# Rework of the opening modulation products: wider weight loads, two column pairs per PSUM bank, and a new schedule that weaves them into the first FFN columns

A Trainium2 kernel in Tile, reviewed for correctness before it was run.

## The reference

~~~python
import math
import jax, jax.numpy as jnp
from jax import lax
import numpy as np
D_MODEL = 2048
BATCH = 1
SEQ = 256
DEPTH = 1
GRID_W = 64
CTX_LEN = 256
N_MOD = 9
D_FF = 5504
A_HEADS = 8
A_HEAD_DIM = 128
A_DIM = A_HEADS * A_HEAD_DIM
A_CHUNK = 128
ROWS_PER_CHUNK = A_CHUNK // GRID_W
SSD_HEADS = 16
SSD_HEAD_DIM = 64
SSD_DIM = SSD_HEADS * SSD_HEAD_DIM
SSD_GROUPS = 2
SSD_HPG = SSD_HEADS // SSD_GROUPS
SSD_STATE = 128
SSD_CHUNK = 128
CONV_W = 5
XBC_DIM = SSD_DIM + 2 * SSD_GROUPS * SSD_STATE
MIX_DIM = A_DIM + SSD_DIM
IN_COLS = 2 * A_DIM + SSD_DIM + XBC_DIM + 2 * SSD_HEADS
EPS = 1e-6
kernel_name = 'hybrid_gmlp_ssd_macaron_prefix_block'
def _rms_norm(x, g):
    xf = x.astype(jnp.float32)
    y = xf * lax.rsqrt(jnp.mean(xf * xf, axis=-1, keepdims=True) + EPS)
    return (y * g.astype(jnp.float32)).astype(x.dtype)
def _layer_norm(x, g, b):
    xf = x.astype(jnp.float32)
    mu = jnp.mean(xf, axis=-1, keepdims=True)
    xc = xf - mu
    y = xc * lax.rsqrt(jnp.mean(xc * xc, axis=-1, keepdims=True) + EPS)
    return (y * g.astype(jnp.float32) + b.astype(jnp.float32)).astype(x.dtype)
def _modulate(h, shift, scale):
    return h * (1.0 + scale) + shift
def _half_ffn(x, mod, k, g, w_gate, w_up, w_down):
    h = _modulate(_rms_norm(x, g), mod[:, :, 3 * k], mod[:, :, 3 * k + 1])
    f = (jax.nn.silu(h @ w_gate) * (h @ w_up)) @ w_down
    return x + 0.5 * mod[:, :, 3 * k + 2] * f
def _dwconv_centred(x, w, b):
    ch = x.shape[-1]
    y = lax.conv_general_dilated(x, w[:, None, :].astype(x.dtype), window_strides=(1,),
                                 padding=[(CONV_W // 2, CONV_W // 2)],
                                 dimension_numbers=('NWC', 'WIO', 'NWC'),
                                 feature_group_count=ch)
    return y + b
def _chunk_mlp(u, v, n_chunks, g, beta, w_s, b_s):
    bsz = u.shape[0]
    v = _layer_norm(jax.nn.gelu(v, approximate=False), g, beta)
    vc = v.reshape(bsz, n_chunks, A_CHUNK, A_HEADS, A_HEAD_DIM)
    s = jnp.einsum('hqk,bckhd->bcqhd', w_s, vc) + b_s.T[:, :, None]
    return jax.nn.gelu(u, approximate=False) * s.reshape(bsz, n_chunks * A_CHUNK, A_DIM)
def _ssd_direction(xs, dt, A, Bm, Cm, h0, with_output):
    bsz, l, _, _ = xs.shape
    nc = l // SSD_CHUNK
    xdt = (xs * dt[..., None]).reshape(bsz, nc, SSD_CHUNK, SSD_GROUPS, SSD_HPG, SSD_HEAD_DIM)
    a_cum = jnp.cumsum((dt * A).reshape(bsz, nc, SSD_CHUNK, SSD_GROUPS, SSD_HPG), axis=2)
    Bc = Bm.reshape(bsz, nc, SSD_CHUNK, SSD_GROUPS, SSD_STATE)
    to_end = jnp.exp(a_cum[:, :, -1:] - a_cum)
    chunk_states = jnp.einsum('bcqgn,bcqgjp->bcgjpn', Bc, xdt * to_end[..., None])
    chunk_decay = jnp.exp(a_cum[:, :, -1])
    def step(h, inp):
        s, d = inp
        return d[..., None, None] * h + s, h
    final, prev = lax.scan(step, h0, (jnp.moveaxis(chunk_states, 1, 0),
                                      jnp.moveaxis(chunk_decay, 1, 0)))
    if not with_output:
        return None, final
    Cc = Cm.reshape(bsz, nc, SSD_CHUNK, SSD_GROUPS, SSD_STATE)
    cb = jnp.einsum('bcqgn,bckgn->bcgqk', Cc, Bc)
    seg = a_cum[:, :, :, None] - a_cum[:, :, None]
    mask = jnp.tril(jnp.ones((SSD_CHUNK, SSD_CHUNK), dtype=bool))[:, :, None, None]
    decay = jnp.where(mask, jnp.exp(jnp.where(mask, seg, 0.0)), 0.0)
    y_diag = jnp.einsum('bcgqk,bcqkgj,bckgjp->bcqgjp', cb, decay, xdt)
    y_off = jnp.einsum('bcqgn,cbgjpn->bcqgjp', Cc, prev) * jnp.exp(a_cum)[..., None]
    return (y_diag + y_off).reshape(bsz, l, SSD_HEADS, SSD_HEAD_DIM), final
def _flip(t):
    return jnp.flip(t, axis=1)
def _mixer(p, n_chunks, h0_f, h0_b, with_output, conv_w, conv_b, dt_bias, a_log, d_skip,
           ssd_norm_g, gmlp_norm_g, gmlp_norm_b, gmlp_w_s, gmlp_b_s, w_out):
    bsz, l, _ = p.shape
    o1 = 2 * A_DIM
    o2 = o1 + SSD_DIM
    o3 = o2 + XBC_DIM
    xbc = jax.nn.silu(_dwconv_centred(p[..., o2:o3], conv_w, conv_b)).astype(jnp.float32)
    xs = xbc[..., :SSD_DIM].reshape(bsz, l, SSD_HEADS, SSD_HEAD_DIM)
    gn = SSD_GROUPS * SSD_STATE
    Bm = xbc[..., SSD_DIM:SSD_DIM + gn].reshape(bsz, l, SSD_GROUPS, SSD_STATE)
    Cm = xbc[..., SSD_DIM + gn:].reshape(bsz, l, SSD_GROUPS, SSD_STATE)
    dt = jax.nn.softplus(p[..., o3:].astype(jnp.float32).reshape(bsz, l, 2, SSD_HEADS)
                         + dt_bias.astype(jnp.float32))
    A = -jnp.exp(a_log.astype(jnp.float32))
    y_f, fin_f = _ssd_direction(xs, dt[:, :, 0], A[0], Bm, Cm, h0_f, with_output)
    y_b, fin_b = _ssd_direction(_flip(xs), _flip(dt[:, :, 1]), A[1], _flip(Bm), _flip(Cm),
                                h0_b, with_output)
    if not with_output:
        return None, fin_f, fin_b
    y = (y_f + _flip(y_b) + d_skip.astype(jnp.float32)[:, None] * xs).reshape(bsz, l, SSD_DIM)
    yz = (y * jax.nn.silu(p[..., o1:o2].astype(jnp.float32))).reshape(bsz, l, SSD_GROUPS, -1)
    yz = yz * lax.rsqrt(jnp.mean(yz * yz, axis=-1, keepdims=True) + EPS)
    ssd_out = (yz.reshape(bsz, l, SSD_DIM) * ssd_norm_g.astype(jnp.float32)).astype(p.dtype)
    a_out = _chunk_mlp(p[..., :A_DIM], p[..., A_DIM:o1], n_chunks, gmlp_norm_g, gmlp_norm_b,
                       gmlp_w_s, gmlp_b_s)
    out = jnp.concatenate([a_out, ssd_out], axis=-1) @ w_out
    return out, fin_f, fin_b
def setup_inputs(seed: int = 0) -> dict:
    key = jax.random.key(seed)
    ks = jax.random.split(key, 32)
    def nrm(k, shape, scale):
        return jax.random.normal(k, shape, jnp.float32) * scale
    def gain(k, shape):
        return 1.0 + 0.02 * jax.random.normal(k, shape, jnp.float32)
    dt0 = jnp.exp(jax.random.uniform(ks[16], (DEPTH, 2, SSD_HEADS), jnp.float32,
                                     minval=math.log(1e-3), maxval=math.log(1e-1)))
    return {
        'x': nrm(ks[0], (BATCH, SEQ, D_MODEL), 1.0),
        'c': nrm(ks[1], (BATCH, D_MODEL), 1.0),
        'ctx': nrm(ks[2], (BATCH, CTX_LEN, D_MODEL), 1.0),
        'c_ctx': nrm(ks[3], (D_MODEL,), 1.0),
        'w_mod': nrm(ks[4], (DEPTH, D_MODEL, N_MOD * D_MODEL), 0.5 * D_MODEL ** -0.5),
        'b_mod': nrm(ks[5], (DEPTH, N_MOD * D_MODEL), 0.02),
        'norm_ffn1': gain(ks[6], (DEPTH, D_MODEL)),
        'ffn1_w_gate': nrm(ks[7], (DEPTH, D_MODEL, D_FF), D_MODEL ** -0.5),
        'ffn1_w_up': nrm(ks[8], (DEPTH, D_MODEL, D_FF), D_MODEL ** -0.5),
        'ffn1_w_down': nrm(ks[9], (DEPTH, D_FF, D_MODEL), D_FF ** -0.5),
        'norm_mix': gain(ks[10], (DEPTH, D_MODEL)),
        'w_in': nrm(ks[11], (DEPTH, D_MODEL, IN_COLS), D_MODEL ** -0.5),
        'conv_w': nrm(ks[12], (DEPTH, CONV_W, XBC_DIM), CONV_W ** -0.5),
        'conv_b': nrm(ks[13], (DEPTH, XBC_DIM), 0.02),
        'dt_bias': dt0 + jnp.log(-jnp.expm1(-dt0)),
        'a_log': jnp.log(jax.random.uniform(ks[14], (DEPTH, 2, SSD_HEADS), jnp.float32,
                                            minval=1.0, maxval=16.0)),
        'd_skip': gain(ks[15], (DEPTH, SSD_HEADS)),
        'ssd_norm_g': gain(ks[17], (DEPTH, SSD_DIM)),
        'gmlp_norm_g': gain(ks[18], (DEPTH, A_DIM)),
        'gmlp_norm_b': nrm(ks[19], (DEPTH, A_DIM), 0.02),
        'gmlp_w_s': nrm(ks[20], (DEPTH, A_HEADS, A_CHUNK, A_CHUNK), A_CHUNK ** -0.5),
        'gmlp_b_s': gain(ks[21], (DEPTH, A_HEADS, A_CHUNK)),
        'w_out': nrm(ks[22], (DEPTH, MIX_DIM, D_MODEL), MIX_DIM ** -0.5),
        'norm_ffn2': gain(ks[23], (DEPTH, D_MODEL)),
        'ffn2_w_gate': nrm(ks[24], (DEPTH, D_MODEL, D_FF), D_MODEL ** -0.5),
        'ffn2_w_up': nrm(ks[25], (DEPTH, D_MODEL, D_FF), D_MODEL ** -0.5),
        'ffn2_w_down': nrm(ks[26], (DEPTH, D_FF, D_MODEL), D_FF ** -0.5),
        'norm_final': gain(ks[27], (D_MODEL,)),
    }
def reference(x, c, ctx, c_ctx, w_mod, b_mod, norm_ffn1, ffn1_w_gate, ffn1_w_up, ffn1_w_down,
              norm_mix, w_in, conv_w, conv_b, dt_bias, a_log, d_skip, ssd_norm_g,
              gmlp_norm_g, gmlp_norm_b, gmlp_w_s, gmlp_b_s, w_out, norm_ffn2, ffn2_w_gate,
              ffn2_w_up, ffn2_w_down, norm_final):
    bsz = x.shape[0]
    rows = x.shape[1] // GRID_W
    lat_chunks = rows // ROWS_PER_CHUNK
    ctx_chunks = ctx.shape[1] // A_CHUNK
    h0 = jnp.zeros((bsz, SSD_GROUPS, SSD_HPG, SSD_HEAD_DIM, SSD_STATE), jnp.float32)
    for i in range(DEPTH):
        last = i == DEPTH - 1
        mod_x = (jax.nn.silu(c) @ w_mod[i] + b_mod[i]).reshape(bsz, 1, N_MOD, D_MODEL)
        mod_c = (jax.nn.silu(c_ctx) @ w_mod[i] + b_mod[i]).reshape(1, 1, N_MOD, D_MODEL)
        x = _half_ffn(x, mod_x, 0, norm_ffn1[i], ffn1_w_gate[i], ffn1_w_up[i], ffn1_w_down[i])
        ctx = _half_ffn(ctx, mod_c, 0, norm_ffn1[i], ffn1_w_gate[i], ffn1_w_up[i], ffn1_w_down[i])
        px = _modulate(_rms_norm(x, norm_mix[i]), mod_x[:, :, 3], mod_x[:, :, 4]) @ w_in[i]
        pc = _modulate(_rms_norm(ctx, norm_mix[i]), mod_c[:, :, 3], mod_c[:, :, 4]) @ w_in[i]
        mp = (conv_w[i], conv_b[i], dt_bias[i], a_log[i], d_skip[i], ssd_norm_g[i],
              gmlp_norm_g[i], gmlp_norm_b[i], gmlp_w_s[i], gmlp_b_s[i], w_out[i])
        out_c, h_f, h_b = _mixer(pc, ctx_chunks, h0, h0, not last, *mp)
        out_x, _, _ = _mixer(px, lat_chunks, h_f, h_b, True, *mp)
        x = x + mod_x[:, :, 5] * out_x
        x = _half_ffn(x, mod_x, 2, norm_ffn2[i], ffn2_w_gate[i], ffn2_w_up[i], ffn2_w_down[i])
        if not last:
            ctx = ctx + mod_c[:, :, 5] * out_c
            ctx = _half_ffn(ctx, mod_c, 2, norm_ffn2[i], ffn2_w_gate[i], ffn2_w_up[i],
                            ffn2_w_down[i])
    return _rms_norm(x, norm_final)
_first_inputs = setup_inputs
def setup_inputs(seed=0):
    import zlib
    import numpy as np
    out = dict(_first_inputs(seed))
    spreads = {}
    factors = {'ctx': 13.524,
     'c_ctx': 13.584,
     'norm_ffn1': 8.0,
     'norm_mix': 6.882,
     'conv_b': 64.0,
     'd_skip': 64.0,
     'ssd_norm_g': 64.0,
     'gmlp_norm_g': 34.701,
     'gmlp_norm_b': 34.075,
     'gmlp_b_s': 33.622,
     'norm_ffn2': 36.162,
     'norm_final': 7.904,
     'a_log': 3.441}
    for name, (base, spread) in spreads.items():
        noise = np.random.default_rng([zlib.crc32(name.encode()), seed]).standard_normal(out[name].shape)
        drawn = base * np.exp(spread * noise) if base else spread * noise
        out[name] = __import__('jax').numpy.asarray(drawn.astype(out[name].dtype))
    for name, factor in factors.items():
        out[name] = (out[name] * factor).astype(out[name].dtype)
    return out
_narrow_inputs = setup_inputs
def setup_inputs(seed=0):
    out = dict(_narrow_inputs(seed))
    wider = {'d_skip': 12.0,
     'ssd_norm_g': 10.13,
     'gmlp_norm_g': 3.43,
     'gmlp_norm_b': 3.42,
     'gmlp_b_s': 3.44,
     'norm_final': 3.11}
    for name, times in wider.items():
        mean = out[name].mean()
        out[name] = (mean + times * (out[name] - mean)).astype(out[name].dtype)
    return out
_drawn_inputs = setup_inputs
def setup_inputs(seed=0):
    import zlib
    import numpy as np
    out = dict(_drawn_inputs(seed))
    spreads = {}
    factors = {'d_skip': 64.0}
    for name, (base, spread) in spreads.items():
        noise = np.random.default_rng([zlib.crc32(name.encode()), seed]).standard_normal(out[name].shape)
        drawn = base * np.exp(spread * noise) if base else spread * noise
        out[name] = __import__('jax').numpy.asarray(drawn.astype(out[name].dtype))
    for name, factor in factors.items():
        out[name] = (out[name] * factor).astype(out[name].dtype)
    return out
~~~

## The kernel before

This version passed the check below.

Parts that the change does not touch are left out, as marked.

~~~python
from collections import deque
from contextlib import ExitStack
import concourse.bass as bass
import concourse.tile as tile
from concourse import mybir
from concourse.masks import make_identity
from concourse._compat import with_exitstack
F32 = mybir.dt.float32
F32R = mybir.dt.float32r
AF = mybir.ActivationFunctionType
ALU = mybir.AluOpType
PSUM = bass.MemoryType.PSUM
P = 128
D = 2048
KT = D // P
KP = KT // 2
DFF = 5504
FT = DFF // P
TX = 256
T = 512
A_DIM = 1024
SSD = 1024
NH = 16
EPS = 1e-6
# ... lines 25 to 27 left out
NSLOT = 70
@with_exitstack
def tile_block(ctx: ExitStack, tc: tile.TileContext, a, out: bass.AP):
    nc = tc.nc
    cp = ctx.enter_context(tc.tile_pool(name="cp", bufs=1))
    sp = ctx.enter_context(tc.tile_pool(name="sp", bufs=NSLOT))
    rp = ctx.enter_context(tc.tile_pool(name="rp", bufs=7))
    wp = ctx.enter_context(tc.tile_pool(name="wp", bufs=3))
    gp = ctx.enter_context(tc.tile_pool(name="gp", bufs=4, space=PSUM))
    dp = ctx.enter_context(tc.tile_pool(name="dp", bufs=2, space=PSUM))
    mp = ctx.enter_context(tc.tile_pool(name="mp", bufs=2, space=PSUM))
# ... lines 39 to 42 left out
    def slot(shape, dt=F32, n="s"):
        return sp.tile(shape, dt, tag="slot", name=uid(n))
    def const(shape, n, dt=F32):
        return cp.tile(shape, dt, tag=n, name=n)
    def small(t, src):
        nc.gpsimd.dma_start(t, src)
    def raw(shape, src):
        t = rp.tile(shape, F32, tag="raw", name=uid("raw"))
        nc.sync.dma_start(t, src)
        return t
    def split(src, shape):
        hi = wp.tile(shape, F32R, tag="hi", name=uid("hi"))
        lo = wp.tile(shape, F32R, tag="lo", name=uid("lo"))
        a = nc.scalar.copy(hi, src)
        b = nc.vector.tensor_tensor(lo, src, hi.bitcast(F32), op=ALU.subtract)
        if pinned[0]:
            pinned[0] -= 1
            tc.keep_in_program_order(a)
            tc.keep_in_program_order(b)
        return hi, lo
    pinned = [0]
    def loaded(shape, src):
        return lambda: split(raw(shape, src), shape)
    def loaded1(w, k0, nk, c0, n):
        def f():
            return parts_of(raw([P, nk, n], krows(w, k0, nk, c0, n)), nk, n)
        return f
    def parts_of(wr, nk, n):
# ... lines 71 to 82 left out
    def bank():
        return gp.tile([P, 512], F32, tag="gu", name=uid("gu"))
    def dbank():
        return dp.tile([P, 512], F32, tag="dn", name=uid("dn"))
    def mbank():
        return mp.tile([P, 512], F32, tag="mi", name=uid("mi"))
    def mm3(ps, w, x, first, last):
        wh, wl = w
        xh, xl = x
        nc.tensor.matmul(ps, lhsT=wh, rhs=xh, start=first, stop=False)
        nc.tensor.matmul(ps, lhsT=wh, rhs=xl, start=False, stop=False)
        nc.tensor.matmul(ps, lhsT=wl, rhs=xh, start=False, stop=last)
    def krows(w, k0, nk, c0, n):
        return w[k0 * P:(k0 + nk) * P, c0:c0 + n].rearrange("(k p) n -> p k n", p=P)
    tt = nc.vector.tensor_tensor
    stt = nc.vector.scalar_tensor_tensor
# ... lines 99 to 106 left out
    small(dsk, a["d_skip"].partition_broadcast(P))
    cv = const([P, 2, KT], "cv")
    nc.sync.dma_start(cv[:, 0, :], a["c"].rearrange("b (p j) -> (b p) j", j=KT))
    nc.sync.dma_start(cv[:, 1, :], a["c_ctx"].rearrange("(p j) -> p j", j=KT))
    v1 = slot([P, P], n="v1")
    v2 = slot([P, P], n="v2")
# ... lines 113 to 115 left out
    vectors = []
    for n, k in (("norm_ffn1", 16), ("norm_mix", 16), ("norm_ffn2", 16), ("conv_b", 12)):
        vectors.append((v1[n1:n1 + k, :], a[n].rearrange("o (r q) -> (o r) q", q=P)))
        off[n] = n1
# ... lines 120 to 128 left out
    for q in range(4):
        for i in range(4):
            t = slot([P, 512], n="xin")
            src = (a["x"] if i < 2 else a["ctx"])[0]
            nc.sync.dma_start(t, src[(i % 2) * P:(i % 2 + 1) * P, q * 512:(q + 1) * 512])
            xin[i, q] = t
            if q and vectors and i % 2:
                nc.sync.dma_start(*vectors.pop(0))
    for dst, src in vectors:
        nc.sync.dma_start(dst, src)
    ident = const([P, P], "ident")
    make_identity(nc, ident)
# ... lines 141 to 143 left out
    nc.gpsimd.tensor_copy(ones_r, ones)
    sc = const([P, KT, 32], "sc")
    nc.gpsimd.memset(sc, 0.0)
    act(sc[:, :, 0:2].rearrange("p j v -> p v j"), cv, AF.Silu)
    def mask(n, step, mult, op):
        m = const([P, P], n)
# ... lines 150 to 154 left out
    LE = mask("LE", 1, -1, ALU.is_ge)
    LT = mask("LT", 1, -1, ALU.is_gt)
    GE = mask("GE", -1, 1, ALU.is_ge)
    GT = mask("GT", -1, 1, ALU.is_gt)
# ... lines 159 to 163 left out
    credit = [0.0]
    def add(load, mm, steps=0, budget=0.0):
        tasks.append([load, mm, [], steps, budget])
    def then(f):
        tasks[-1][2].append(f)
    def play(*steps):
        add(None, lambda _: [f(*args) for f, *args in steps])
    def work(budget):
        credit[0] = min(credit[0], 3.0) + budget
        while side and credit[0] > 0:
            cost, f = side.popleft()
            credit[0] -= cost
# ... lines 176 to 178 left out
    def staged(items, lag=1):
        for t in range(len(items) + lag * (max(len(i) for i in items) - 1)):
            for j in range(len(items)):
                if j <= t and (t - j) % lag == 0 and (t - j) // lag < len(items[j]):
                    side.append(items[j][(t - j) // lag])
    def run():
        ready = deque()
        n = 0
        for t in range(len(tasks)):
            while n < len(tasks) and n <= t + 2:
                ready.append(tasks[n][0] and tasks[n][0]())
                n += 1
            load, mm, after, steps, budget = tasks[t]
            mm(ready.popleft())
            for f in after:
                f()
            step(steps)
            work(budget)
    XT = [slot([P, 2, TX], n="xt") for _ in range(KP)]
    XC = [slot([P, 2, TX], n="xc") for _ in range(KP)]
    def xpair(kp, v):
        return (XT if v == 0 else XC)[kp]
    def xcol(k, v):
        return xpair(k // 2, v)[:, k % 2, :]
    def rstd(r, src, n):
        ts(r, src, 1.0 / n, EPS, op0=ALU.mult, op1=ALU.add)
        act(r, r, AF.Sqrt)
        nc.vector.reciprocal(r, r)
    root_of_one = const([P, 1], "root_of_one")
    def root_table():
        tc.keep_in_program_order(act(root_of_one, ones[:, 0:1], AF.Sqrt))
    def rstd_rows(sums, nt, new=mbank):
        st = {}
        def total():
            ps = new()
            for j, pieces in enumerate(sums()):
                for i, x in enumerate(pieces):
                    nc.tensor.matmul(ps[:, j:j + 1], lhsT=x, rhs=ones[:, 0:1], start=(i == 0), stop=(i == len(pieces) - 1))
            st["ps"] = ps
        def root():
            r = slot([P, nt], n="r")
            rstd(r, st["ps"][:, 0:nt], D)
            dg = st["dg"] = slot([P, nt, P], n="dg")
            tt(dg, ident.unsqueeze(1).broadcast_to([P, nt, P]), r.unsqueeze(2).broadcast_to([P, nt, P]), op=ALU.mult)
        def spread():
            ps = new()
            nc.tensor.matmul(ps[:, 0:nt * P], lhsT=ones, rhs=st["dg"], start=True, stop=True)
            R = st["R"] = slot([P, nt * P], n="R")
            nc.scalar.copy(R, ps[:, 0:nt * P])
        return st, [(0.0, total), (1.0, root), (0.0, spread)]
    acc = []
    for kp in range(KP):
        for v in range(2):
            ps = bank()
            for k in range(2):
                for i in range(2):
                    kx = 2 * kp + k
                    nc.tensor.transpose(ps[:, k * TX + i * P:k * TX + (i + 1) * P],
                                        xin[2 * v + i, kx // 4][:, (kx % 4) * P:(kx % 4 + 1) * P], ident)
            x = xpair(kp, v)
            (nc.vector.tensor_copy if kp % 2 == 0 or v == 0 else nc.scalar.copy)(x, ps.rearrange("p (k t) -> p k t", k=2))
            sq = slot([P, 2, TX], n="sq")
            act(sq, x, AF.Square)
            if kp == 0:
                acc.append(sq)
            else:
                (ptt if v else tt)(acc[v], acc[v], sq, op=ALU.add)
    hh, hl = [], []
    def h_new():
        hh.clear()
        hl.clear()
        for _ in range(KT):
            hh.append(slot([P, T], F32R, n="hh"))
            hl.append(slot([P, T], F32R, n="hl"))
    def modulated(kp, vs, R, G, S):
        st = {}
        a0, a1 = vs[0] * TX, (vs[-1] + 1) * TX
        def scale():
            for v in vs:
                st[v] = slot([P, 2, TX], n="xr")
                tt(st[v], xpair(kp, v), R(v).unsqueeze(1).broadcast_to([P, 2, TX]), op=ALU.mult)
        def affine():
            for i in range(2):
                k = 2 * kp + i
                t = st["t", i] = slot([P, a1 - a0], n="t")
                for dst in (hh[k][:, a0:a1], t):
                    for v in vs:
                        act(dst[:, v * TX - a0:(v + 1) * TX - a0], st[v][:, i, :], AF.Identity, scale=G(k, v), bias=S(k, v))
        def parts():
            for i in range(2):
                k = 2 * kp + i
                tt(hl[k][:, a0:a1], st["t", i], hh[k][:, a0:a1].bitcast(F32), op=ALU.subtract)
        return [(0.7, scale), (0.1, affine), (0.8 * len(vs), parts)]
    vt = const([P, 272], "vt")
    def small_turn():
        vps = bank()
        nc.tensor.transpose(vps[:, 0:n1], v1[0:n1, :], ident[0:n1, 0:n1])
        nc.tensor.transpose(vps[:, 128:204], v2[0:76, :], ident[0:76, 0:76])
        nc.tensor.transpose(vps[:, 256:384], v3, ident)
        nc.vector.tensor_copy(vt[:, 0:n1], vps[:, 0:n1])
        nc.vector.tensor_copy(vt[:, n1:n1 + 76], vps[:, 128:204])
        nc.vector.tensor_copy(vt[:, n1 + 76:], vps[:, 256:384])
    def vec(n, j, k=1):
        return vt[:, off[n] + j:off[n] + j + k]
    def convw(w, j):
        return vt[:, n1 + w * 12 + j:n1 + w * 12 + j + 1]
    def bmod(part, t, n):
        s = part * KT + t
        s = n1 + 76 + s if s < 128 else n1 + 60 + s - 128
        return vt[:, s:s + n]
    wmod = a["w_mod"][0].rearrange("(p j) n -> p j n", j=KT)
    MOD = [const([P, KT, 2 if p_ < 5 else 1], f"mod{p_}") for p_ in range(9)]
    def mod_load(part, tp, j0):
        n0 = part * D + tp * 256
        return wmod[:, j0:j0 + 4, n0:n0 + 256]
    def gemv(ps, w, j0, pin=None):
        for i in range(4):
            mm = nc.tensor.matmul(
                ps[32 * i:32 * i + 32, :], lhsT=sc[:, j0 + i, :], rhs=w(i),
                start=(j0 == 0), stop=(j0 == KT - 4),
            )
            if pin:
                pin(mm)
    def mod_take(ps, parts):
        st = {}
        def copy():
            st["m"] = slot([P, 512], n="m")
            tc.keep_in_program_order(nc.vector.tensor_copy(st["m"], ps))
        def turn():
            pt = mbank()
            for i in range(4):
                nc.tensor.transpose(pt[:, i * P:(i + 1) * P], st["m"][:, i * P:(i + 1) * P], ident)
            for i, (part, tp) in enumerate(parts):
                dst = MOD[part][:, 2 * tp:2 * tp + 2, :]
                nc.vector.tensor_reduce(
                    out=dst,
                    in_=pt[:, i * 256:(i + 1) * 256].rearrange("p (t g w) -> p t w g", g=4, w=32)[:, :, 0:2, :],
                    axis=mybir.AxisListType.X, op=ALU.add,
                )
                tt(dst, dst, bmod(part, 2 * tp, 2).unsqueeze(2).broadcast_to([P, 2, 2]), op=ALU.add)
        return copy, turn
    def scale_of(part, n, k0=0, k1=KT):
        m = MOD[part][:, k0:k1, :]
        stt(m, m, 1.0, vec(n, k0, k1 - k0).unsqueeze(2).broadcast_to([P, k1 - k0, m.shape[2]]),
            op0=ALU.add, op1=ALU.mult)
    def column(part):
        return lambda k, v: MOD[part][:, k, v:v + 1]
    def background():
        late = deque()
        def close(accs, dst, bias):
            st = {}
            def total():
                ps = mbank()
                for g in range(4):
                    nc.tensor.matmul(ps[32 * g:32 * g + 32, :], lhsT=ones[:, 0:32], rhs=accs[g], start=True, stop=True)
                st["m"] = slot([P, 512], n="m")
                nc.scalar.copy(st["m"], ps)
            def turn():
                pt = mbank()
                for i in range(4):
                    nc.tensor.transpose(pt[:, i * P:(i + 1) * P], st["m"][:, i * P:(i + 1) * P], ident)
                tt(dst, pt.rearrange("p (t g w) -> p g t w", g=4, w=32)[:, :, :, 0], bias, op=ALU.add)
            return total, turn
        for p_ in (2, 3, 4, 6, 7, 5, 8):
            nv = 2 if p_ < 5 else 1
            for q0 in range(0, 4, 4 // nv):
                accs = []
                for q in range(q0, q0 + 4 // nv):
                    acc = [slot([P, 512], n="macc") for _ in range(nv)]
                    accs += acc
                    n0 = p_ * D + q * 512
                    for j0 in range(0, KT, 2):
                        w = raw([P, 2, 512], wmod[:, j0:j0 + 2, n0:n0 + 512])
                        for i in range(2):
                            for v in range(nv):
                                s = sc[:, j0 + i, v:v + 1]
                                if j0 + i == 0:
                                    tc.keep_in_program_order(ts(acc[v], w[:, 0, :], s, None, op0=ALU.mult))
                                else:
                                    tc.keep_in_program_order(stt(acc[v], w[:, i, :], s, acc[v], op0=ALU.mult, op1=ALU.add))
                        if late:
                            late.popleft()()
                        yield
                if nv == 1:
                    dst = MOD[p_][:, :, 0].rearrange("p (g t) -> p g t", g=4)
                    bias = bmod(p_, 0, KT).rearrange("p (g t) -> p g t", g=4)
                else:
                    dst = MOD[p_][:, 4 * q0:4 * q0 + 8, :].rearrange("p (c t) v -> p c v t", c=2)
                    bias = bmod(p_, 4 * q0, 8).rearrange("p (c t) -> p c t", c=2).unsqueeze(2).broadcast_to([P, 2, 2, 4])
                late.extend(close(accs, dst, bias))
                if p_ == 2:
                    late.append(lambda m=MOD[2][:, 4 * q0:4 * q0 + 8, :]: (
                        ts(m, m, 0.5, None, op0=ALU.mult), gates_done.append(1)))
        while late:
            late.popleft()()
        ts(MOD[8], MOD[8], 0.5, None, op0=ALU.mult)
        scale_of(4, "norm_mix")
        scale_of(7, "norm_ffn2")
    gates_done = []
    bg = background()
    credits = [0.0]
    def step(n=1):
        credits[0] += n
        while credits[0] >= 1:
            credits[0] -= 1
            next(bg, None)
    wg, wu, wd = (a["ffn1_w_" + n][0] for n in ("gate", "up", "down"))
    h_new()
    N0 = 3
    def first_mods(kp):
        ps = mbank()
        def piece(i, part, j0):
            w = raw([P, 4, 256], mod_load(part, kp, j0))
            return lambda: gemv(ps[:, i * 256:(i + 1) * 256], lambda x: w[:, x, :], j0, tc.keep_in_program_order)
        pieces = [piece(i, part, j0) for i, part in enumerate((1, 0)) for j0 in range(0, KT, 4)]
        return pieces, mod_take(ps, ((1, kp), (0, kp)))
    mods = [first_mods(kp) for kp in range(2)]
    R0, pieces = rstd_rows(lambda: [[acc[j // 2][:, i, (j % 2) * P:(j % 2 + 1) * P] for i in range(2)] for j in range(4)], 4, dbank)
    def first_h(kp, take, copied=False):
        scale, affine, parts = modulated(
            kp, (0, 1), lambda v: R0["R"][:, v * TX:(v + 1) * TX], column(1), column(0))
        if not copied:
            take[0]()
        scale[1]()
        take[1]()
        scale_of(1, "norm_ffn1", 2 * kp, 2 * kp + 2)
        affine[1]()
        parts[1]()
    (total, root, spread), (m0, take0), (m1, take1) = [f for _, f in pieces], *mods
    for f in (*m0, total, small_turn, root, *m1[:3], spread, lambda: first_h(0, take0), *m1[3:], take1[0]):
        f()
    g0 = []
    def first_cols(kp, n, w):
        def mm(hl_):
            hi, lo = hl_
            if not g0:
                g0.extend([bank() for _ in range(4)] + [dbank() for _ in range(2)])
            for i in range(2):
                k = 2 * kp + i
                for t in range(N0):
                    c = slice(t * P, (t + 1) * P)
                    mm3(g0[n * N0 + t], (hi[:, i, c], lo[:, i, c]), (hh[k], hl[k]), k == 0, k == KT - 1)
                    for f in between.get((kp, n, i * N0 + t), ()):
                        f()
        def before(hl_):
            if n == 0 and kp + 2 < KP:
                weave(kp)
            mm(hl_)
        add(loaded([P, 2, N0 * P], krows(w, 2 * kp, 2, 0, N0 * P)), before)
    between = {(0, 0, 1): [lambda: first_h(1, take1, True)]}
    def weave(kp):
        pieces, take = first_mods(kp + 2)
        for j, f in enumerate(pieces):
            at = (j * 3 + 1) // 2 - j % 2
            between.setdefault((kp, at // 6, at % 6), []).append(f)
        between.setdefault((kp, 1, 5), []).append(take[0])
        between.setdefault((kp + 1, 0, 1), []).append(lambda: first_h(kp + 2, take, True))
    def gated(dst, g, u):
        s = slot([P, T], n="sg")
        act(s, g, AF.Silu)
        tt(s, s, u, op=ALU.mult)
        h = slot([P, T], F32R, n="ah")
        l = slot([P, T], F32R, n="al")
        nc.scalar.copy(h, s)
        tt(l, s, h.bitcast(F32), op=ALU.subtract)
        dst.append((h, l))
    for kp in range(KP):
        for n, w in enumerate((wg, wu)):
            first_cols(kp, n, w)
    def pair(m, dst, steps):
        ps = {}
        def unit(n, w, k0):
            def mm(hl_):
                hi, lo = hl_
                if k0 == 0:
                    ps[n] = [bank(), bank()]
                for i in range(4):
                    k = k0 + i
                    for t in range(2):
                        c = slice(t * P, (t + 1) * P)
                        mm3(ps[n][t], (hi[:, i, c], lo[:, i, c]), (hh[k], hl[k]), k == 0, k == KT - 1)
            add(loaded([P, 4, 256], krows(w, k0, 4, m * P, 256)), mm, steps)
        for n, w in enumerate((wg, wu)):
            for k0 in range(0, KT, 4):
                unit(n, w, k0)
        for t in range(2):
            then(lambda t=t: gated(dst, ps[0][t], ps[1][t]))
    def down(m0, n, act_t, vs, after=lambda dg: None, steps=1, budget=0.0):
        a0, a1 = vs[0] * TX, (vs[-1] + 1) * TX
        def fold(d, ps):
            while len(gates_done) <= d // 8:
                next(bg)
            for v in vs:
                x = xcol(d, v)
                stt(x, ps[:, v * TX:(v + 1) * TX], MOD[2][:, d, v:v + 1], x, op0=ALU.mult, op1=ALU.add)
        def unit(dg, st, f0, fn):
            def mm(hl_):
                hi, lo = hl_
                if f0 == 0:
                    st.extend([(dbank if dg % 2 else bank)() for _ in range(2)])
                for dd in range(2):
                    c = slice(dd * P, (dd + 1) * P)
                    for i in range(fn):
                        f = f0 + i
                        h, l = act_t[f]
                        mm3(st[dd][:, a0:a1], (hi[:, i, c], lo[:, i, c]), (h[:, a0:a1], l[:, a0:a1]), f == 0, f == n - 1)
            add(loaded([P, fn, 256], krows(wd, m0 + f0, fn, dg * 256, 256)), mm, steps, budget)
        for dg in range(KP):
            st = []
            for f0 in range(0, n, 4):
# ... lines 489 to 492 left out
    def mixer_norm(v):
        st = {}
        def squares(kp):
            sq = slot([P, 2, TX], n="sq")
            act(sq, xpair(kp, v), AF.Square)
            if kp == 0:
                st["acc"] = sq
            else:
                tt(st["acc"], st["acc"], sq, op=ALU.add)
        def chain():
            R, pieces = rstd_rows(lambda: [[st["acc"][:, i, j * P:(j + 1) * P] for i in range(2)] for j in range(2)], 2)
            side.extend(pieces)
            staged([modulated(kp, (v,), lambda _: R["R"], column(4), column(3)) for kp in range(KP)])
        return squares, chain
    m = 0
    chunks = [7, 8, 8, 6, 6, 8]
    for ci, n in enumerate(chunks):
        m0 = m
        act_t = []
        if m == 0:
            for t in range(N0):
                then(lambda t=t, dst=act_t: gated(dst, g0[t], g0[N0 + t]))
            m = N0
        while m < m0 + n:
            pair(m, act_t, 1.5 if ci == 0 else 1.2)
            m += 2
        if ci < len(chunks) - 1:
            down(m0, n, act_t, (0, 1), steps=0.9 if ci == 0 else 0.7)
    then(lambda: [None for _ in bg])
    then(root_table)
    for v in range(2):
        squares, chain = mixer_norm(v)
        down(m0, n, act_t, (v,), squares, 0, 0.7)
        if v == 0:
            then(h_new)
# ... lines 528 to 530 left out
    def tok_block(w, r0, c0, n, lh, ll, ks, pss, new, budget=2.0, lag=0):
        late = deque()
        nk = len(ks)
        def mms(idx, hi, lo, c):
            cs = slice(c * P, (c + 1) * P)
            k = ks[idx]
            mm3(pss[c][:, 0:n], (lh(k)[:, cs], ll(k)[:, cs]), (hi, lo), idx == 0, idx == nk - 1)
        def flush(cnt):
            while late and cnt:
                mms(*late.popleft())
                cnt -= 1
        def unit(u, un):
            def mm(hl_):
                if u == 0:
                    pss.extend([new() for _ in range(2)])
                if not lag:
                    hi, lo = hl_
                    hl_ = [(hi[:, i, :], lo[:, i, :]) for i in range(un)]
                for i in range(un):
                    mms(u + i, *hl_[i], 0)
                    late.append((u + i, *hl_[i], 1))
                    if len(late) > lag:
                        flush(1)
            add(loaded1(w, r0 + ks[u], un, c0, n) if lag else loaded([P, un, n], krows(w, r0 + ks[u], un, c0, n)),
                mm, 0, budget)
        for u in range(0, nk, 2):
            unit(u, min(2, nk - u))
        return flush
    KS = list(range(KT))
    hk = (lambda k: hh[k]), (lambda k: hl[k])
    def proj(c0, func, n, dst):
        pss = []
        tok_block(win, 0, c0, 512, hk[0], hk[1], KS, pss, bank)
        def take(c):
            t = slot([P, 512], n=n)
            act(t, pss[c], func)
            dst.append(t)
        for c in range(2):
            then(lambda c=c: take(c))
    zs = {0: [], 1: []}
    proj(O1, AF.Silu, "zs", zs[0])
# ... lines 572 to 574 left out
    def dt_columns():
        def mm(w):
            pdt.append(dbank())
            for j in range(0, KT, 4):
                for n, x in enumerate((hh, hl)):
                    for g in range(4):
                        nc.tensor.matmul(pdt[0][32 * g:32 * g + 32, :], lhsT=w[:, j + g, :], rhs=x[j + g].bitcast(F32),
                                         start=(j == 0 and n == 0), stop=(j == KT - 4 and n == 1))
        add(lambda: raw([P, KT, 32], krows(win, 0, KT, O3, 32)), mm)
    def bc_unit(k0):
        def mm(hl_):
            hi, lo = hl_
            if k0 == 0:
                pbc.extend(b()[:, 0:w] for b, w in ((bank, T), (bank, T), (dbank, TX), (dbank, TX)))
            for i in range(2):
                k = k0 + i
                for t, ps in enumerate(pbc):
                    c = slice(t * P, (t + 1) * P)
                    w = ps.shape[1]
                    mm3(ps, (hi[:, i, c], lo[:, i, c]), (hh[k][:, 0:w], hl[k][:, 0:w]), k == 0, k == KT - 1)
        add(loaded([P, 2, 512], krows(win, k0, 2, O2 + 8 * P, 512)), mm, 0, 3.8)
    def bc_columns():
        for k0 in range(0, KT, 2):
            bc_unit(k0)
    sgb = []
    DT = const([P, 4, 32], "DT")
    AA = const([P, 4, 32], "AA")
    AAP = []
    EX = const([P, 4, 96], "EX")
    DTE = const([P, 4, 32], "DTE")
    CTE = const([P, 2, 16], "CTE")
    def dt_chain():
        st = {}
        def take():
            st["dts"] = slot([P, T], n="dts")
            nc.vector.tensor_copy(st["dts"], pdt[0])
            act(alog_bc, alog_bc, AF.Exp)
        def turn():
            pt = mbank()
            for i in range(4):
                nc.tensor.transpose(pt[:, i * P:(i + 1) * P], st["dts"][:, i * P:(i + 1) * P], ident)
            xb = st["xb"] = slot([P, 4, 32], n="xb")
            nc.vector.tensor_reduce(out=xb, in_=pt.rearrange("p (i g h) -> p i h g", i=4, g=4),
# ... lines 618 to 620 left out
            act(ee, xb, AF.Abs)
            act(ee, ee, AF.Exp, scale=-1.0)
        def plus():
            xb, ee = st["xb"], st["ee"]
            uu = slot([P, 4, 32], n="uu")
            ts(uu, ee, 1.0, None, op0=ALU.add)
            act(DT, uu, AF.Ln)
            cr = slot([P, 4, 32], n="cr")
            ts(cr, uu, -1.0, None, op0=ALU.add)
            tt(cr, ee, cr, op=ALU.subtract)
            nc.vector.reciprocal(uu, uu)
            tt(cr, cr, uu, op=ALU.mult)
            ts(xb, xb, 0.0, None, op0=ALU.max)
            tt(cr, cr, xb, op=ALU.add)
            tt(DT, DT, cr, op=ALU.add)
            stt(AA, DT, -1.0, alog_bc.unsqueeze(1).broadcast_to([P, 4, 32]), op0=ALU.mult, op1=ALU.mult)
        def sums():
            pe = mbank().rearrange("p (i c) -> p i c", i=4)
            AAP.extend(halves(AA, [P, 4, 32], "AA"))
            af, ab = AA[:, :, 0:16], AA[:, :, 16:32]
            for o, w, m_, r_ in ((0, 16, GT, af), (16, 16, LT, ab), (64, 16, LE, af), (80, 16, GE, ab), (32, 32, ones, AA)):
                nc.tensor.matmul(pe[:, :, o:o + w], lhsT=m_, rhs=r_, start=True, stop=True)
            act(EX, pe[:, :, 0:96], AF.Exp)
            tt(DTE, DT, EX[:, :, 0:32], op=ALU.mult)
            for d in range(2):
                tt(CTE[:, d, :], DTE[:, 2 + d, d * 16:d * 16 + 16], EX[:, 3 - d, 32 + d * 16:48 + d * 16], op=ALU.mult)
        return [(0.6, take), (0.4, turn), (2.4, plus), (0.2, sums)]
    def hb(v, n=8, w=64):
        return v.unsqueeze(2).broadcast_to([P, n, w])
# ... lines 650 to 658 left out
    BT = slot([P, 2, TX], n="BT")
    CT = slot([P, 2, TX], n="CT")
    def conv(j, pss, n):
        ns = 1 if j >= 10 else 2
        x, y = slot([P, ns, TX], n="cx"), slot([P, ns, TX], n="cy")
        def take():
            nc.scalar.copy(x, pss[n].rearrange("p (s t) -> p s t", s=ns))
            act(y, x, AF.Identity, scale=convw(2, j), bias=vec("conv_b", j))
        def taps():
            for q in (0, 1, 3, 4):
                o = q - 2
                d0, d1 = max(0, -o), TX - max(0, o)
                stt(y[:, :, d0:d1], x[:, :, d0 + o:d1 + o], convw(q, j), y[:, :, d0:d1], op0=ALU.mult, op1=ALU.add)
            if j >= 10:
# ... lines 673 to 677 left out
        def turn():
            pt = mbank()
            for i in range(4):
                nc.tensor.transpose(pt[:, i * P:(i + 1) * P], y[:, i // 2, (i % 2) * P:(i % 2 + 1) * P], ident)
            for i in range(4):
                s, c = i // 2, i % 2
                if j >= 8:
                    dst = btm[s][:, c, (j - 8) * P:(j - 7) * P]
                else:
                    dst = xtm[s, c, j // 4][:, (j % 4) * P:(j % 4 + 1) * P]
                (nc.vector.tensor_copy if i % 2 else nc.scalar.copy)(dst, pt[:, i * P:(i + 1) * P])
        return [(0.0, take), (3.0 if ns == 2 else 1.6, taps)] + ([(0.5, turn)] if j < 10 else [])
    def bc_side():
        c = [conv(8 + i, pbc, i) for i in range(4)]
# ... lines 692 to 695 left out
    then(bc_side)
    def x_block(j0, budget):
        pss = []
        def unit(k0):
            def mm(hl_):
                hi, lo = hl_
                if k0 == 0:
                    pss.extend([bank() for _ in range(4)])
                for t, i in ((t, i) for t in range(4) for i in range(2)):
                        k = k0 + i
                        c = slice(t * P, (t + 1) * P)
                        mm3(pss[t], (hi[:, i, c], lo[:, i, c]), (hh[k], hl[k]), k == 0, k == KT - 1)
            add(loaded([P, 2, 512], krows(win, k0, 2, O2 + j0 * P, 512)), mm, 0, budget)
        for k0 in range(0, KT, 2):
            unit(k0)
        def banks_out():
            c = [conv(j0 + i, pss, i) for i in range(4)]
            for stages in c:
                stages.pop(0)[1]()
            staged(c)
        then(banks_out)
# ... lines 717 to 719 left out
    def states(d, g):
        c1, c2 = (0, 1) if d == 0 else (1, 0)
        xw, ps = {}, {}
        def weigh(s, c):
            def f():
                xw[s, c] = slot([P, 512], n="xw")
                w = CTE if (s, c) == (1, c1) else DTE
                o = d * 16 + g * 8
                tt(h3(xw[s, c]), h3(xtm[s, c, g]), hb(w[:, d, g * 8:g * 8 + 8] if w is CTE else w[:, s * 2 + c, o:o + 8]),
                   op=ALU.mult)
            return f
        def mm(p, s, c, start, stop):
            nc.tensor.matmul(p, lhsT=btm[s][:, c, g * P:(g + 1) * P], rhs=xw[s, c], start=start, stop=stop)
        def s1():
            ps["ctx"] = dbank()
            mm(ps["ctx"], 1, c1, True, False)
        def s2():
            mm(ps["ctx"], 1, c2, False, True)
            h = prev[c1, d, g] = slot([P, 512], n="h")
            nc.scalar.copy(h, ps["ctx"])
        def s3():
            p = dbank()
            mm(p, 0, c1, True, True)
            q = prev[c2, d, g] = slot([P, 512], n="q")
            tt(h3(q), h3(prev[c1, d, g]), dec(0, c1, d, g), op=ALU.mult)
# ... lines 745 to 747 left out
    def cbs():
        cb = mbank().rearrange("p (i q) -> p i q", i=4)
        for c in range(2):
            for g in range(2):
                cs = slice(c * P, (c + 1) * P)
                nc.tensor.matmul(cb[:, c * 2 + g, :], lhsT=BT[:, g, cs], rhs=CT[:, g, cs], start=True, stop=True)
        for n, m_ in (("U", LE), ("L", GE)):
            cbt[n] = slot([P, 4, P], n="cb")
# ... lines 756 to 862 left out
    def gate_weights(q):
        st = {}
        def load():
            st["w"] = slot([P, 4, P], n="wsr")
            small(st["w"], a["gmlp_w_s"][0, q * 4:q * 4 + 4].rearrange("h q k -> q h k"))
# ... lines 868 to 886 left out
    def v_affine(q):
        ws = {}
        def load():
            for n in ("gmlp_norm_g", "gmlp_norm_b"):
                ws[n] = slot([P, 512], n="gbc")
# ... lines 892 to 897 left out
    def gate_heads(q, c):
        st = {}
        def mm():
            st["ps"] = mbank()
            for i in range(4):
# ... lines 903 to 933 left out
    Y = {}
# ... lines 935 to 943 left out
    gate_parts = {}
    def gate_row(part, q):
        if q == 0:
            gate_parts[part] = halves(MOD[part], [P, KT, 1], f"gate{part}")
# ... lines 948 to 954 left out
        nc.scalar.copy(grows[part, q], ps)
    def rows(part, q):
        side.append((0.1, lambda: gate_row(part, q)))
    def residuals():
# ... lines 959 to 972 left out
    def ffn2_norm(i):
# ... lines 974 to 983 left out
        def turn(q):
# ... lines 985 to 991 left out
            for k in range(0, 4, 2):
                nc.scalar.copy(h2[0][q * 2 + k // 2][:, :, cs], t[:, k:k + 2, :])
        def parts(q):
            t = st["t", q]
            for k in range(0, 4, 2):
# ... lines 997 to 1014 left out
    F = {}
# ... lines 1016 to 1046 left out
    def accumulate(pss, q, first):
        for i in range(2):
# ... lines 1049 to 1051 left out
            else:
                tt(F[i, q], F[i, q], pss[i], op=ALU.add)
    def down2(m0, n):
        for q in range(4):
            pss = []
# ... lines 1057 to 1062 left out
    def cut(u):
        wg0.extend(parts_of(wr[u], 2, 512))
    def gate0(c, k0, k1):
        for k in range(k0, k1):
            if k == 0:
# ... lines 1068 to 1154 left out
_INS = [
# ... lines 1156 to 1160 left out
def kernel(**inputs):
# ... lines 1162 to 1168 left out
    for name in _INS:
        v = _np.ascontiguousarray(inputs[name])
        arrays[f"in_{name}_dram"] = v
        args[name] = nc.dram_tensor(f"in_{name}_dram", v.shape, _mybir.dt.from_np(v.dtype), kind="ExternalInput").ap()
    out = nc.dram_tensor("out_0_dram", (1, TX, D), F32, kind="ExternalOutput").ap()
# ... lines 1174 to 1178 left out
~~~

## The change

The shift and scale vectors of the first half FFN are computed from `w_mod` while the first gate and up columns already run. The change fetches those weights as rows of 512 columns for two column pairs at a time, so each DMA has longer runs, and gives each modulation part its own PSUM bank. The last two pairs keep the 256-column form. Loads are queued in `later` and issued by `ahead()` a fixed two steps before use, and matmuls, copies, turns and `first_h` calls are placed at numbered positions between the matmul triples of `first_cols`.

~~~diff
--- before.py
+++ after.py
@@ -287,19 +287,8 @@
         s = n1 + 76 + s if s < 128 else n1 + 60 + s - 128
         return vt[:, s:s + n]
     wmod = a["w_mod"][0].rearrange("(p j) n -> p j n", j=KT)
     MOD = [const([P, KT, 2 if p_ < 5 else 1], f"mod{p_}") for p_ in range(9)]
-    def mod_load(part, tp, j0):
-        n0 = part * D + tp * 256
-        return wmod[:, j0:j0 + 4, n0:n0 + 256]
-    def gemv(ps, w, j0, pin=None):
-        for i in range(4):
-            mm = nc.tensor.matmul(
-                ps[32 * i:32 * i + 32, :], lhsT=sc[:, j0 + i, :], rhs=w(i),
-                start=(j0 == 0), stop=(j0 == KT - 4),
-            )
-            if pin:
-                pin(mm)
     def mod_take(ps, parts):
         st = {}
         def copy():
             st["m"] = slot([P, 512], n="m")
@@ -384,56 +373,97 @@
             next(bg, None)
     wg, wu, wd = (a["ffn1_w_" + n][0] for n in ("gate", "up", "down"))
     h_new()
     N0 = 3
-    def first_mods(kp):
-        ps = mbank()
-        def piece(i, part, j0):
-            w = raw([P, 4, 256], mod_load(part, kp, j0))
-            return lambda: gemv(ps[:, i * 256:(i + 1) * 256], lambda x: w[:, x, :], j0, tc.keep_in_program_order)
-        pieces = [piece(i, part, j0) for i, part in enumerate((1, 0)) for j0 in range(0, KT, 4)]
-        return pieces, mod_take(ps, ((1, kp), (0, kp)))
-    mods = [first_mods(kp) for kp in range(2)]
+    def first_mods(k0, cnt):
+        steps, turns = [], []
+        def bank_of(parts):
+            st = {}
+            def half(i, j0):
+                w = []
+                part, kp = parts[i]
+                n0 = part * D + kp * 256
+                def load():
+                    for x in range(2):
+                        if cnt == 2:
+                            w.append(raw([P, 2, 512], wmod[:, j0 + 2 * x:j0 + 2 * x + 2, n0:n0 + 512]))
+                        else:
+                            w.append(raw([P, 4, 256], wmod[:, j0 + 4 * x:j0 + 4 * x + 4, n0:n0 + 256]))
+                def run_():
+                    if not st:
+                        st["ps"] = mbank()
+                        st["take"] = mod_take(st["ps"], parts)
+                    for y in range(4 if cnt == 2 else 8):
+                        j, g = j0 + y, y % 4
+                        o, src = (st["ps"], w[y // 2][:, y % 2, :]) if cnt == 2 else (
+                            st["ps"][:, i * 256:(i + 1) * 256], w[y // 4][:, g, :])
+                        tc.keep_in_program_order(nc.tensor.matmul(
+                            o[32 * g:32 * g + 32, :], lhsT=sc[:, j, :], rhs=src, start=(j < 4), stop=(j >= KT - 4)))
+                return load, run_
+            if cnt == 2:
+                steps.extend(half(0, j0) for j0 in range(0, KT, 4))
+            else:
+                steps.extend(half(i, j0) for i in range(2) for j0 in range(0, KT, 8))
+            steps.append((None, lambda: st["take"][0]()))
+            turns.append(lambda: st["take"][1]())
+        if cnt == 2:
+            for part in (1, 0):
+                bank_of(((part, k0), (part, k0 + 1)))
+        else:
+            bank_of(((1, k0), (0, k0)))
+        turns.append(lambda: scale_of(1, "norm_ffn1", 2 * k0, 2 * (k0 + cnt)))
+        return steps, turns
     R0, pieces = rstd_rows(lambda: [[acc[j // 2][:, i, (j % 2) * P:(j % 2 + 1) * P] for i in range(2)] for j in range(4)], 4, dbank)
-    def first_h(kp, take, copied=False):
-        scale, affine, parts = modulated(
-            kp, (0, 1), lambda v: R0["R"][:, v * TX:(v + 1) * TX], column(1), column(0))
-        if not copied:
-            take[0]()
-        scale[1]()
-        take[1]()
-        scale_of(1, "norm_ffn1", 2 * kp, 2 * kp + 2)
-        affine[1]()
-        parts[1]()
-    (total, root, spread), (m0, take0), (m1, take1) = [f for _, f in pieces], *mods
-    for f in (*m0, total, small_turn, root, *m1[:3], spread, lambda: first_h(0, take0), *m1[3:], take1[0]):
+    def first_h(kp):
+        for _, f in modulated(kp, (0, 1), lambda v: R0["R"][:, v * TX:(v + 1) * TX], column(1), column(0)):
+            f()
+    m0, t0 = first_mods(0, 2)
+    for load, _ in m0:
+        if load:
+            load()
+    total, root, spread = [f for _, f in pieces]
+    for f in (*[f for _, f in m0[:5]], total, small_turn, root, *[f for _, f in m0[5:7]], t0[0], spread,
+              *[f for _, f in m0[7:]], *t0[1:], lambda: first_h(0)):
         f()
+    between = {1: [lambda: first_h(1)]}
+    later = []
+    def place(at, f):
+        between.setdefault(at, []).append(f)
+    def weave(k0, cnt, at):
+        steps, turns = first_mods(k0, cnt)
+        for (load, f), x in zip(steps, at):
+            if load:
+                later.append(load)
+            place(x, f)
+            if load:
+                place(x, ahead)
+        place(at[len(steps)], lambda: [t() for t in turns])
+        place(at[len(steps)], lambda: first_h(k0))
+        if cnt == 2:
+            place(12 * k0 + 13, lambda: first_h(k0 + 1))
+    def ahead():
+        if later:
+            later.pop(0)()
+    weave(2, 2, [1, 3, 5, 7, 8, 9, 11, 13, 15, 16, 17])
+    weave(4, 2, [19, 21, 24, 26, 27, 29, 32, 34, 37, 38, 39])
+    weave(6, 1, [42, 46, 50, 54, 55, 56])
+    weave(7, 1, [58, 62, 66, 70, 71, 73])
     g0 = []
     def first_cols(kp, n, w):
         def mm(hl_):
             hi, lo = hl_
             if not g0:
                 g0.extend([bank() for _ in range(4)] + [dbank() for _ in range(2)])
+                ahead()
+                ahead()
             for i in range(2):
                 k = 2 * kp + i
                 for t in range(N0):
                     c = slice(t * P, (t + 1) * P)
                     mm3(g0[n * N0 + t], (hi[:, i, c], lo[:, i, c]), (hh[k], hl[k]), k == 0, k == KT - 1)
-                    for f in between.get((kp, n, i * N0 + t), ()):
+                    for f in between.get(12 * kp + 6 * n + i * N0 + t, ()):
                         f()
-        def before(hl_):
-            if n == 0 and kp + 2 < KP:
-                weave(kp)
-            mm(hl_)
-        add(loaded([P, 2, N0 * P], krows(w, 2 * kp, 2, 0, N0 * P)), before)
-    between = {(0, 0, 1): [lambda: first_h(1, take1, True)]}
-    def weave(kp):
-        pieces, take = first_mods(kp + 2)
-        for j, f in enumerate(pieces):
-            at = (j * 3 + 1) // 2 - j % 2
-            between.setdefault((kp, at // 6, at % 6), []).append(f)
-        between.setdefault((kp, 1, 5), []).append(take[0])
-        between.setdefault((kp + 1, 0, 1), []).append(lambda: first_h(kp + 2, take, True))
+        add(loaded([P, 2, N0 * P], krows(w, 2 * kp, 2, 0, N0 * P)), mm)
     def gated(dst, g, u):
         s = slot([P, T], n="sg")
         act(s, g, AF.Silu)
         tt(s, s, u, op=ALU.mult)
~~~

## The check

The check is the build for the chip, then a run in the instruction-level simulator with its race detector on. The run must end, and the outputs must be finite and agree with the reference within bounds. The ways it can end:

A. it passes
B. a data race: two accesses to the same memory (SBUF, PSUM or DRAM) that nothing orders, a PSUM bank conflict among them
C. a semaphore race: a wait that different increments can meet, or an increment or clear that is not ordered with a wait and can change what the wait sees
D. deadlock or hang: instructions wait on each other for ever, whether the build finds the cycle, the simulator stops, or the run times out
E. NaN or inf turns up in an output or on the way
F. wrong values: finite, but they differ from the reference by more than the check allows
G. a read of memory that was never written or still holds another tile's data, or an access out of bounds
H. the build refuses the kernel: no space, an operand or instruction that the hardware rules do not allow, or a check of the builder such as low-precision accumulation
I. the chip stops the program with an error

## The review, before the run

**Position schedule against `hh`/`hl` (least trusted).** `first_cols(kp, n, w)` runs the functions of position `12 * kp + 6 * n + i * N0 + t` after the `mm3` at that position. The triples of `kp` therefore occupy 12kp to 12kp+11. They read `hh[2*kp]`, `hl[2*kp]` first, then `2*kp+1`. The only writer of those tiles is `first_h(kp)`, through `affine` and `parts`, so it must be placed at 12kp−1 or earlier.

| Call | Placed at | First read | Result |
|---|---|---|---|
| `first_h(0)` | prologue | 0 | safe |
| `first_h(1)` | 1 | 12 | safe |
| `first_h(2)` | 17 | 24 | safe |
| `first_h(3)` | 12·2+13 = 37 | 36 | late |
| `first_h(4)` | 39 | 48 | safe |
| `first_h(5)` | 12·4+13 = 61 | 60 | late |
| `first_h(6)` | 56 | 72 | safe |
| `first_h(7)` | 73 | 84 | safe |

The late ones come from `place(12 * k0 + 13, lambda: first_h(k0 + 1))`. The old code placed `first_h(kp + 2)` at `(kp + 1, 0, 1)`, which is 12(q−1)+1 for pair q. The prologue's `between = {1: [lambda: first_h(1)]}` follows the same rule. For q = k0+1 that gives 12·k0+1, so the new expression is a whole pair late.

At positions 36 and 37, `mm3` reads `hh[6]` and `hl[6]` for t = 0 and 1 before any instruction has written them. The same happens to `hh[10]`, `hl[10]` at 60 and 61.

Tile derives dependencies from trace order, so the later write becomes a write-after-read and cannot be moved ahead. The tiles are fresh from `h_new()`, with no earlier write to fall back on. Since a tile gets its slot at its first write, the read meets either no slot at all or unwritten or foreign bytes. If the bytes did get through, they would enter `g0` and spread to everything after.

**Load and run counts.** There are 8+8+4+4 = 24 queued loads. Two `ahead()` calls come at the first `mm` and one after each run. Before run i, loads 0 to i+1 have been issued, so `w` is always filled. The `zip` lengths agree: 10 steps with 11 positions, and 5 steps with 6. Safe.

**`raw` slots (7).** In the weave at most two loads, four tiles, wait, plus one weight tile that is split at once. The prologue issues 16 loads ahead, as the old one did, and the matmuls that free them take as operands only those loads, `sc` and a bank. Both shapes, `[P,2,512]` and `[P,4,256]`, take 4 KiB per partition. Safe.

**`mbank` (2).** Each part's bank is copied out before the next part's bank starts: 8 before 9, 16 before 19, 27 before 29, 38 before 42, 55 before 58. The turns use the freed banks. `total` and `spread` use `dbank`. Safe.

**PSUM accumulation.** Each of the four quadrants gets `start` for j < 4 and `stop` for j ≥ 12. The Trainium skill's page "PSUM — Partial Sum Buffer" says a starting matmul clears written-bits over the whole bank in the quadrants it writes, but not data. With `cnt == 1` the column halves run one after the other, so the second start cannot disturb an open group. Safe.

**Indices.** With `cnt == 2`, `n0` covers pairs k0 and k0+1, and `w[y // 2][:, y % 2, :]` selects row j0+y. With `cnt == 1`, `w[y // 4][:, g, :]` does too. `mod_take` maps the two 256-column halves to the same `parts`. `scale_of` covers 2·k0 to 2·(k0+cnt) once, after the turns. Safe.

**`vt` and `R0`.** `small_turn` precedes `t0[0]`, and `spread` precedes `first_h(0)`. Safe.

**`slot` (70).** About 48 long-lived tiles, plus `R`, two `m` and a few temporaries. One extra `m` fits.

**Numerics.** The same fp32 products are summed in the same groups.

The remaining doubt is how the fault is reported: as a read of an unwritten tile, as a stuck slot allocation, or as a builder refusal.

A 3%, B 2%, C 1%, D 12%, E 5%, F 2%, G 65%, H 9%, I 1%

Forecast: G

## The result

The version read memory that it had not written, or went out of bounds.

~~~text
RuntimeError: Attempt to read data for sbuf tensor hh_80_333 (id: 94) accessed memory that's potentially conflicting with
  - xin_14_111 (line 44, id: 23)
~~~

## The repair

A later version passed the same check. Against the failing version:

~~~diff
--- before.py
+++ after.py
@@ -433,19 +433,19 @@
         for (load, f), x in zip(steps, at):
             if load:
                 later.append(load)
             place(x, f)
             if load:
                 place(x, ahead)
         place(at[len(steps)], lambda: [t() for t in turns])
         place(at[len(steps)], lambda: first_h(k0))
         if cnt == 2:
-            place(12 * k0 + 13, lambda: first_h(k0 + 1))
+            place(12 * k0 + 1, lambda: first_h(k0 + 1))
     def ahead():
         if later:
             later.pop(0)()
     weave(2, 2, [1, 3, 5, 7, 8, 9, 11, 13, 15, 16, 17])
     weave(4, 2, [19, 21, 24, 26, 27, 29, 32, 34, 37, 38, 39])
     weave(6, 1, [42, 46, 50, 54, 55, 56])
     weave(7, 1, [58, 62, 66, 70, 71, 73])
     g0 = []
     def first_cols(kp, n, w):
~~~

## Why

**The lines.** In `first_cols`, the functions of position `12 * kp + 6 * n + i * N0 + t` run after the `mm3` at that position. Pair `kp` therefore occupies positions 12·kp to 12·kp+11. Its first triple reads `hh[2*kp]` and `hl[2*kp]`. Those tiles are written only by `first_h(kp)`, so `first_h(kp)` has to sit at 12·kp−1 or earlier.

The fault is this line in `weave`:

`place(12 * k0 + 13, lambda: first_h(k0 + 1))`

It handles the second pair of a two-pair load, q = k0+1. Since 12·k0+13 = 12·q+1, it lands inside the range of pair q itself, two triples late.

**The order of events.** `weave(2, 2, ...)` puts `first_h(3)` at position 37. Pair 3 begins at 36:

- at 36 (n = 0, i = 0, t = 0), `mm3` reads `hh[6]` and `hl[6]`;
- at 37 (t = 1), `mm3` reads them again;
- only after that triple does `first_h(3)` run and write them for the first time.

`weave(4, 2, ...)` does the same to `hh[10]` and `hl[10]` at 60 and 61. The `cnt == 1` calls do not take this branch.

Because Tile derives order from the code as written, the late write counts as a write after a read and is held behind it. Nothing in the schedule can put it first.

**The message.** The first matmul of `mm3` takes `rhs=xh`, so an `hh` tile is touched before its `hl` twin. That fits the name `hh_80_333`.

The number 80 also fits `hh[6]` under one assumption. Suppose `uid` counts from 1 over all names, and the left-out lines before `h_new()` use one number, for `v3`. Then:

- `v1`, `v2` and `v3` take 1 to 3;
- the 16 `xin` tiles take 4 to 19;
- the 16 `XT` and `XC` tiles take 20 to 35;
- the 16 pairs of `gu` and `sq` take 36 to 67;
- `hh[k]` is 68+2k, so `hh[6]` is 80.

The definition of `uid` is left out, so this is support and not proof.

`hh` and `xin` tiles share the tag `slot`. The bytes at the address used for `hh_80` had last been an `xin` tile and had not been rewritten, so the simulator refused the read.

**The repair.** One expression changes: `12 * k0 + 13` becomes `12 * k0 + 1`. `first_h(3)` moves to 25, before the read at 36, and `first_h(5)` to 49, before 60. What they need is ready by then, because the turns and `scale_of` for both pairs of each weave sit at 17 and 39. This cures the fault, since the write now precedes every read in code order. It does not merely silence the check.

The wide loads, the `later` queue, the bank assignment and all four position lists are unchanged in the version that passed, so none of them caused this failure.

**Not settled.** The output does not show how a tile with no earlier write came to have an address at the read. The second late pair, at 60 and 61, was never reached. Its fault rests on the same arithmetic.

## On a chip

Yes, by the code: at positions 36, 37, 60 and 61 the matmuls would multiply whatever bytes lie at those tiles' addresses into the gate accumulators `g0[0]` and `g0[1]`, and the output would be wrong. Nothing in the code stops such a read, and the late write follows it in any case. Not run on a chip.

## The review in hindsight

The review was right, and its forecast of G matched. The deciding step was turning the position formula into a deadline, "so it must be placed at 12kp−1 or earlier", and then tabulating every `first_h` call against it. Two rows, 37 against 36 and 61 against 60, failed.

It confirmed the error against the replaced code. The old `(kp + 1, 0, 1)` for pair `kp + 2` is 12(q−1)+1, which gives 12·k0+1, the expression the repair uses.

It left open whether the read would meet "either no slot at all or unwritten or foreign bytes". The run showed foreign bytes. The parts it marked safe stayed unchanged in the version that passed.

## What to carry to other kernels

When work is placed at numbered positions in a flattened loop, turn each producer's position and its consumer's first read into plain numbers and compare them for every index. Check each branch of the placing code separately: here only the two-at-a-time branch was off, and by a whole pair. Tile orders accesses as the code writes them, so a producer written after its reader is not moved ahead but is held behind the read.
